# A change to a kernel

A Trainium2 kernel in raw Bass. Each change is traced through the code before it is run; then its result is given, and at the end why.

## The inputs

From the reference program:

~~~python
D_MODEL = 1024
BATCH = 1
SEQ = 256
DEPTH = 4
GRID_W = 64
CTX_LEN = 256
N_MIXERS = 3
Q_BLOCK = 128
ROPE_THETA = 10000.0
EPS = 1e-6
NEG_INF = -1e30
CONV_WIDTH = 3
N_MOD = 6
A_HEADS = 8
A_KV_HEADS = 2
A_HEAD_DIM = D_MODEL // A_HEADS
FILTER_BANDS = 16
FILTER_EMB_DIM = 1 + 2 * FILTER_BANDS
FILTER_WIDTH = 64
FILTER_SIN_FREQ = 1.0
DECAY_TARGET = 1e-2
DECAY_FAST_PCT = 0.3
DECAY_SLOW_PCT = 1.5
C_HEADS = 16
C_KV_HEADS = 2
C_HEAD_DIM = D_MODEL // C_HEADS
WINDOW = 128
D_FF = 2816
N_A = (DEPTH + 2) // 3
N_B = (DEPTH + 1) // 3
N_C = DEPTH // 3
kernel_name = "hybrid_interleaved_dit_ctx_prefix"
_drawn_inputs = setup_inputs
def setup_inputs(seed: int = 0) -> dict:
    key = jax.random.key(seed)
    ks = iter(jax.random.split(key, 40))
    def nrm(shape, scale=1.0):
        return jax.random.normal(next(ks), shape, jnp.float32) * scale
    d = D_MODEL
    a_cols = (A_HEADS + 2 * A_KV_HEADS) * A_HEAD_DIM
    c_cols = (C_HEADS + 2 * C_KV_HEADS) * C_HEAD_DIM
    return {
        'x': nrm((BATCH, SEQ, d)),
        'c': nrm((BATCH, d)),
        'ctx': nrm((BATCH, CTX_LEN, d)),
        'c_ctx': nrm((d,)),
        'mod_w': nrm((DEPTH, d, N_MOD * d), d ** -0.5),
        'mod_b': nrm((DEPTH, N_MOD * d), 0.02),
        'norm_g': 1.0 + nrm((DEPTH, 4, d), 0.05),
        'ffn_w_up': nrm((DEPTH, d, 2 * D_FF), d ** -0.5),
        'ffn_conv_w': nrm((DEPTH, CONV_WIDTH, D_FF), CONV_WIDTH ** -0.5),
        'ffn_conv_b': nrm((DEPTH, D_FF), 0.02),
        'ffn_w_down': nrm((DEPTH, D_FF, d), D_FF ** -0.5),
        'a_w_qkv': nrm((N_A, d, a_cols), d ** -0.5),
        'a_q_gain': 1.0 + nrm((N_A, A_HEAD_DIM), 0.05),
        'a_k_gain': 1.0 + nrm((N_A, A_HEAD_DIM), 0.05),
        'a_w_out': nrm((N_A, A_HEADS * A_HEAD_DIM, d), (A_HEADS * A_HEAD_DIM) ** -0.5),
        'b_w_in': nrm((N_B, d, 3 * d), d ** -0.5),
        'b_b_in': nrm((N_B, 3 * d), 0.02),
        'b_conv_w': nrm((N_B, CONV_WIDTH, 3 * d), CONV_WIDTH ** -0.5),
        'b_conv_b': nrm((N_B, 3 * d), 0.02),
        'b_f_w1': nrm((N_B, FILTER_EMB_DIM, FILTER_WIDTH), FILTER_EMB_DIM ** -0.5),
        'b_f_b1': nrm((N_B, FILTER_WIDTH), 0.1),
        'b_f_w2': nrm((N_B, FILTER_WIDTH, FILTER_WIDTH), FILTER_WIDTH ** -0.5),
        'b_f_b2': nrm((N_B, FILTER_WIDTH), 0.1),
        'b_f_w3': nrm((N_B, FILTER_WIDTH, FILTER_WIDTH), FILTER_WIDTH ** -0.5),
        'b_f_b3': nrm((N_B, FILTER_WIDTH), 0.1),
        'b_f_w4': nrm((N_B, FILTER_WIDTH, 2 * d), FILTER_WIDTH ** -0.5),
        'b_skip': nrm((N_B, d)),
        'b_w_out': nrm((N_B, d, d), d ** -0.5),
        'b_b_out': nrm((N_B, d), 0.02),
        'c_w_qkv': nrm((N_C, d, c_cols), d ** -0.5),
        'c_b_qkv': nrm((N_C, c_cols), 0.02),
        'c_sink': nrm((N_C, C_HEADS)),
        'c_w_out': nrm((N_C, C_HEADS * C_HEAD_DIM, d), (C_HEADS * C_HEAD_DIM) ** -0.5),
        'c_b_out': nrm((N_C, d), 0.02),
    }
def setup_inputs(seed=0):
    import zlib
    import numpy as np
    out = dict(_drawn_inputs(seed))
    spreads = {}
    factors = {'ffn_conv_b': 4.547,
     'a_q_gain': 4.871,
     'a_k_gain': 4.345,
     'b_b_in': 3.776,
     'b_conv_b': 4.085,
     'b_b_out': 23.629,
     'c_b_qkv': 4.864,
     'c_sink': 8.0,
     'c_b_out': 4.963}
    for name, (base, spread) in spreads.items():
        noise = np.random.default_rng([zlib.crc32(name.encode()), seed]).standard_normal(out[name].shape)
        drawn = base * np.exp(spread * noise) if base else spread * noise
        out[name] = jnp.asarray(drawn.astype(out[name].dtype))
    for name, factor in factors.items():
        out[name] = (out[name] * factor).astype(out[name].dtype)
    return out
~~~

## The kernel

This version passes the check below. Parts that the changes do not touch are left out, as marked.

~~~python
import math
from contextlib import ExitStack
import numpy as np
import concourse.bass as bass
from concourse import mybir
F32 = mybir.dt.float32
F32R = mybir.dt.float32r
ALU = mybir.AluOpType
ACT = mybir.ActivationFunctionType
AX = mybir.AxisListType
P = 128
D = 1024
KT = D // P
SEQ = 256
CTX = 256
TOK = SEQ + CTX
DEPTH = 4
GRID_W = 64
DFF = 2816
FM = DFF // P
EPS = 1e-6
TW = 256
A_HEADS, A_KV, A_DH = 8, 2, 128
C_HEADS, C_KV, C_DH = 16, 2, 64
FEMB, FW = 33, 64
NMOD = 6
MB = NMOD * D // TW
NFREQ = 2 * SEQ
KIND = [i % 3 for i in range(DEPTH)]
ROWS = [("norm_g", DEPTH * 4 * KT), ("ffn_conv_w", DEPTH * 3 * FM), ("ffn_conv_b", DEPTH * FM),
        ("mod_b", DEPTH * NMOD * KT), ("c", KT), ("c_ctx", KT), ("a_q_gain", 2), ("a_k_gain", 2),
        ("b_b_in", 3 * KT), ("b_conv_w", 9 * KT), ("b_conv_b", 3 * KT), ("b_skip", KT), ("b_b_out", KT),
        ("c_b_qkv", 10), ("c_b_out", KT)]
ROW0 = {}
_n = 0
for _name, _k in ROWS:
    ROW0[_name] = _n
    _n += _k
NPAR = -(-_n // P)
TILES = []
FIRST = {}
# ... lines 42 to 62 left out
def constants():
# ... lines 64 to 66 left out
        axis = dh // 2
# ... lines 68 to 87 left out
    for kv in range(C_KV):
# ... lines 89 to 91 left out
        mats += [dup, (rot.astype(np.float64) @ dup).astype(f)]
    mask = np.zeros((2, P, TOK), f)
    for b in range(2):
# ... lines 95 to 101 stand in the diff
    ang = (omega[:, None] * bands[None, :]).astype(f)
    z = np.concatenate([t, np.cos(ang), -np.sin(ang)], axis=-1).astype(f)
    out["k_zt"] = np.ascontiguousarray(z.T)
    rates = np.abs(np.linspace(math.log(1e-2) / 0.3, math.log(1e-2) / 1.5, D, dtype=f))
    out["k_decay"] = np.exp(-t * rates[None, :]).astype(f)
# ... lines 107 to 118 left out
    inv_im[0] = 1.0 / NFREQ * np.cos(np.pi * np.arange(SEQ))
    out["k_idft"] = np.concatenate([inv_re, inv_im], axis=0).astype(f)
    return out
def build(nc, a, out):
    es = ExitStack()
# ... lines 124 to 130 stand in the diff
        def place(name, shape, dt=F32, at=None):
            n = -(-4 * math.prod(shape[1:]) // 32) * 32
            off = cur[0] if at is None else at
            if at is None:
                cur[0] += n
                assert cur[0] <= base + 4 * slab_words, (name, cur[0] - base, 4 * slab_words)
            return nc.alloc_sbuf_tensor_at(name, shape, dt, offset=off)
        H = place("h", [P, KT, TOK])
        U_AT = cur[0]
# ... lines 140 to 147 left out
        WL = place("w_lo", [P, 2, KT * TW], F32R)
        SQ_AT = cur[0]
        SQ = place("squares", [P, 2, TOK])
        CV = place("conv", [P, 2, TOK])
        MR = place("mod_raw", [P, 2, 4, TW])
# ... lines 153 to 161 stand in the diff
        small = place("small", [P, 2, 5, 4])
        q_scale = place("q_scale", [P, 2, 4 * A_HEADS])
        sinkb = place("sink", [P, C_HEADS])
# ... lines 165 to 170 stand in the diff
            got, at = [], M0
            for name, shape, off in items:
                at = M0 + off if off is not None else at
                n = 4 * math.prod(shape[1:])
                assert at + n <= M_END, name
                got.append(place(name, shape, at=at))
                at += n
            return got
        OM, TC = region(("o_mixer", [P, KT, TOK], 0), ("normed", [P, KT, TOK], None))
        (QK, KD, VT, RT, RC, SM, PB, PT, XR, PR) = region(
# ... lines 181 to 183 left out
            ("x_rows", [P, 4, D], 4 * (26 * TOK + ROPE_COLS)), ("par_rows", [P, NPAR, P], None))
        (X0, XV, BF, DF, HS, HD, DC, W4, FWT, FBI) = region(
            ("x0", [P, KT, TOK], 0), ("x1v", [P, KT, TOK], None), ("filter_spec", [P, 5, D], None),
            ("dft", [P, 2, 6 * P], None), ("h_sum", [P, 2, D], None), ("h_diff", [P, 2, D], None),
# ... lines 188 to 196 stand in the diff
        cosT, sinT = RC[:, 0:TOK], RC[:, TOK:2 * TOK]
        def rope_mat(m):
            return RC[:, 2 * TOK + m * P:2 * TOK + (m + 1) * P]
        maskT = RC[:, 2 * TOK + 5 * P:ROPE_COLS].rearrange("p (b k) -> p b k", b=2)
        lo4 = es.enter_context(nc.psum_tensor("lo4", [P, 4, 512], F32))
        stat = es.enter_context(nc.psum_tensor("stat", [P, 512], F32))
        modp = es.enter_context(nc.psum_tensor("modp", [P, 512], F32))
        hi2 = es.enter_context(nc.psum_tensor("hi2", [P, 2, 512], F32))
        bank = [lo4[:, 0, :], lo4[:, 1, :], lo4[:, 2, :], lo4[:, 3, :], stat[:, :], modp[:, :], hi2[:, 0, :], hi2[:, 1, :]]
        raw_in = [sem("raw_in0"), sem("raw_in1")]
        hi_ready, lo_ready, tile_done = sem("hi_ready"), sem("lo_ready"), sem("tile_done")
        mod_in = [sem("mod_in0"), sem("mod_in1")]
        mod_step, mod_reduced, mod_final = sem("mod_step"), sem("mod_reduced"), sem("mod_final")
        rows_in, rows_clear, const_in, x_in, tab_in = (sem("rows_in"), sem("rows_clear"), sem("const_in"),
                                                       sem("x_in"), sem("tab_in"))
        start_in = sem("start_in")
        consts_set, par_turned, par_ready, silu_ready = (sem("consts_set"), sem("par_turned"), sem("par_ready"),
                                                         sem("silu_ready"))
        x_turned, h_loaded = sem("x_turned"), sem("h_loaded")
        sq_ready, sq_added, stat_step, root_ready = (sem("sq_ready"), sem("sq_added"), sem("stat_step"),
                                                     sem("root_ready"))
# ... lines 218 to 224 stand in the diff
        mf_ready, mh_ready, ml_ready = sem("mf_ready"), sem("mh_ready"), sem("ml_ready")
        out_turned, out_copied, out_stored = sem("out_turned"), sem("out_copied"), sem("out_stored")
        q_evac, q_sq, q_turned, q_root, q_cos, q_roped = (sem("q_evac"), sem("q_sq"), sem("q_turned"), sem("q_root"),
                                                          sem("q_cos"), sem("q_roped"))
        v_turned, v_ready = sem("v_turned"), sem("v_ready")
        s_ready, s_masked, s_max, s_exp, s_norm = (sem("s_ready"), sem("s_masked"), sem("s_max"), sem("s_exp"),
                                                   sem("s_norm"))
        p_turned, p_ev_lat, p_ev_ctx, pv_done, ao_hi, ao_lo = (sem("p_turned"), sem("p_ev_lat"), sem("p_ev_ctx"),
                                                               sem("pv_done"), sem("ao_hi"), sem("ao_lo"))
        z_evac, z_tap, z_conv = sem("z_evac"), sem("z_tap"), sem("z_conv")
        f_mm, f_arg, f_sin, f_h, f_spec, f_sev = (sem("f_mm"), sem("f_arg"), sem("f_sin"), sem("f_h"), sem("f_spec"),
# ... lines 236 to 241 left out
        def col(name, r, n=1):
            return par[:, ROW0[name] + r:ROW0[name] + r + n]
        ATT = [i for i in range(DEPTH) if KIND[i] != 1]
        EV = {i: 12 if KIND[i] == 0 else 10 for i in ATT}
        HEADS = {i: A_HEADS if KIND[i] == 0 else C_HEADS for i in ATT}
        VCH = {i: 2 if KIND[i] == 0 else 1 for i in ATT}
# ... lines 248 to 281 left out
        SQO, SQH, ROOT = {}, {}, {}
# ... lines 283 to 285 left out
        for k in range(2 * DEPTH):
# ... lines 287 to 294 left out
            na, nm = na + KT - 3, nm + 3
            SUMMED["o", k] = nm
# ... lines 297 to 351 stand in the diff
                name, j, r0, nr, c0, w = TILES[n]
                if n >= 2:
                    sp.wait_ge(lo_ready, n - 1)
                src = a[name][j, r0 * P:(r0 + nr) * P, c0:c0 + w].rearrange("(k p) n -> p k n", p=P)
                sp.dma_start(RAW[:, n % 2, 0:nr * w].rearrange("p (k n) -> p k n", n=w),
                             src).then_inc(raw_in[n % 2], 16)
            def mod(k):
                layer, r = divmod(k, 2 * MB)
                if k >= MOD0 + 2:
# ... lines 361 to 393 stand in the diff
                        mod(x + 2)
            for t in range(2):
                sp.wait_ge(out_copied, 2 * t + 2)
                sp.dma_start(out[0, t * P:t * P + P, :], XR[:, t, :]).then_inc(out_stored, 16)
            sp.wait_ge(out_stored, 32)
        @block.tensor
        def _(pe):
            mm = nc.tensor.matmul
            def reduce_mod(k):
                layer, r = divmod(k, 2 * MB)
                if r % 2 == 0:
                    return
                if r == 1 and layer > 0:
                    pe.wait_ge(mod_final, layer + 1)
                pe.wait_ge(mod_step, 8 * (k - MOD0 + 1))
                for v in range(2):
                    for cc in range(2):
                        at = v * NMOD * KT + (r // 2) * 2 + cc
# ... lines 412 to 417 stand in the diff
                if first and q >= 2:
                    pe.wait_ge(*released(q - 2))
# ... lines 420 to 422 left out
                for k in range(nr):
                    if arrive:
                        arrive(kt0 + k)
                    for m in range(w // P):
                        o = bank[b0 + m][:, s0:N]
                        c = slice(m * P, (m + 1) * P)
                        x, y = hi[:, kt0 + k, s0:N], lo[:, kt0 + k, s0:N]
                        mm(o, h3[:, k, c], x, start=(first and k == 0), stop=False)
                        mm(o, h3[:, k, c], y, start=False, stop=False)
                        ins = mm(o, l3[:, k, c], x, start=False, stop=(last and k == nr - 1))
# ... lines 433 to 438 stand in the diff
                        reduce_mod(x)
            def first_tiles(n, q, sub, widths):
# ... lines 441 to 458 left out
            def u_norm(k):
                for v in range(UV[k]):
                    for c in range(KT):
                        sum_squares(SQH[k] + KT * v + c, bank[6 + v][:, 0:SEQ], c == 0, c == KT - 1)
            pe.wait_ge(const_in, 16)
            pe.wait_ge(rows_in, 16 * N_ROW_DMAS)
            for t in range(NPAR):
                last = nc.tensor.transpose(bank[6 + t // 4][:, (t % 4) * P:(t % 4 + 1) * P], PR[:, t, :], ident)
            last.then_inc(par_turned, 1)
            pe.wait_ge(x_in, 64)
            for c in range(KT):
                if c >= 4:
                    pe.wait_ge(h_loaded, c - 3)
                for t in range(4):
# ... lines 473 to 492 stand in the diff
                if r >= 2:
                    pe.wait_ge(q_roped, g - 1)
# ... lines 495 to 522 left out
            def attention(i):
                G, A = ahead(HEADS, i), KIND[i] == 0
# ... lines 525 to 550 left out
                def turn(h):
# ... lines 552 to 561 left out
                    for kt in range(4):
                        for b in range(2):
                            last = nc.tensor.transpose(bank[kt // 2][:, (kt % 2) * SEQ + b * P:(kt % 2) * SEQ + (b + 1) * P],
                                                       PB[:, h % 2, b, kt * P:(kt + 1) * P], ident)
                    if ctx:
                        for kt in range(2):
                            for b in range(2):
                                last = nc.tensor.transpose(bank[2][:, kt * CTX + b * P:kt * CTX + (b + 1) * P],
                                                           PB[:, h % 2, 2, b * CTX + kt * P:b * CTX + (kt + 1) * P], ident)
                    last.then_inc(p_turned, 1)
                def pv(h):
# ... lines 573 to 577 left out
                    for kt in range(4):
                        last = mm(bank[3][:, 0:SEQ], VT[:, kt, vc:vc + P], PT[:, h % 2, kt // 2, (kt % 2) * SEQ:(kt % 2 + 1) * SEQ],
                                  start=(kt == 0), stop=(kt == 3))
                    if ctx:
                        pe.wait_ge(p_ev_ctx, CTXG(i) + h + 1)
                        for kt in range(2):
                            last = mm(bank[3][:, SEQ:TOK], VT[:, 2 + kt, vc:vc + P], PT[:, h % 2, 2, kt * CTX:(kt + 1) * CTX],
# ... lines 585 to 606 stand in the diff
                        pe.wait_ge(tab_in, TAB_AT[1])
                        pe.wait_ge(mod_final, 3)
                        mm(bank[6][0:FW, 0:SEQ], FWT[0:FEMB, 0:FW], FA[0:FEMB, 0, :], start=True, stop=True).then_inc(f_mm, 1)
# ... lines 610 to 614 left out
                elif t < 7:
# ... lines 616 to 619 left out
                    for d in range(2):
                        ps = slice(FW * d, FW * d + FW)
                        last = mm(bank[6 + d], FA[ps, 1, tt * P:(tt + 1) * P], W4[ps, hf * 512:(hf + 1) * 512],
# ... lines 623 to 636 left out
            def long_conv():
# ... lines 638 to 662 left out
                def inverse(w):
# ... lines 664 to 669 left out
                    for c in range(4):
                        for j in range(4):
                            last = mm(bank[6 + c // 2][:, (c % 2) * SEQ:(c % 2 + 1) * SEQ], YS[:, w % 2, j, c * P:(c + 1) * P],
                                      IF[:, j, :], start=(j == 0), stop=(j == 3))
                    last.then_inc(c_inv, 1)
# ... lines 675 to 677 left out
                for w in range(4):
                    if w < 3:
                        forward(w + 1)
                    inverse(w)
                    if w < 2:
# ... lines 683 to 689 stand in the diff
                    filter_stage(0)
                    filter_stage(1)
# ... lines 692 to 696 left out
                else:
# ... lines 698 to 702 left out
                    turn_q(i, 1)
                    for t in range(2, 6):
# ... lines 705 to 710 stand in the diff
                    G, per = ahead(HEADS, i), HEADS[i] // KT
                    arrive = lambda k, G=G, per=per: pe.wait_ge(ao_lo, G + per * (k + 1))
                n0, q0 = FIRST["out", i], PAIR0["out", i]
# ... lines 714 to 727 left out
            for x in range(4):
                t, g = divmod(x, 2)
                for c in range(4):
                    if t == 0:
                        cc = 4 * g + c
                        pe.wait_ge(h_even if cc % 2 == 0 else h_odd, R0[-1] // 2 + cc // 2 + 1)
                    last = nc.tensor.transpose(bank[x][:, c * P:(c + 1) * P], H[:, 4 * g + c, t * P:(t + 1) * P], ident)
                last.then_inc(out_turned, 1)
        @block.scalar
        def _(act):
            f = nc.scalar.activation
            def hi(n):
                if n >= NT:
                    return
                words = TILES[n][3] * TILES[n][5]
                act.wait_ge(raw_in[n % 2], 16 * (n // 2 + 1))
                if n >= 2:
                    act.wait_ge(tile_done, n - 1)
                f(WH[:, n % 2, 0:words], RAW[:, n % 2, 0:words], ACT.Copy).then_inc(hi_ready, 1)
            def square(s, src, N, **kw):
                if s >= 2:
                    act.wait_ge(*USED[s - 2])
                f(SQ[:, s % 2, 0:N], src, ACT.Square, **kw).then_inc(sq_ready, 1)
            def root(s, src, dst):
                act.wait_ge(stat_step, s)
                f(dst, src, ACT.Sqrt, scale=1.0 / D, bias=eps[:, :]).then_inc(root_ready, 1)
# ... lines 754 to 760 stand in the diff
                        if k == 0:
                            act.wait_ge(h_loaded, c + 1)
                        elif v < OV[k - 1]:
# ... lines 764 to 769 stand in the diff
                    for c in range(KT):
                        act.wait_ge(un_ready, U0[k] + KT * v + c + 1)
                        b = modv[:, v, shift + c:shift + c + 1]
                        if c % 2:
                            f(UH[:, c, s], TC[:, c, s], ACT.Identity, bias=b)
                            f(TC[:, c, s], TC[:, c, s], ACT.Identity, bias=b).then_inc(us_ready, 1)
                        else:
                            f(UH[:, c, s], TC[:, c, s], ACT.Identity, bias=b).then_inc(uh_ready, 1)
            def o_chunks(k, t, q, dst, N, bias, n):
# ... lines 779 to 786 left out
                    o_root(k)
                for m in range(2):
# ... lines 789 to 806 stand in the diff
                def q_norm(r):
                    g = turns_ahead(i) + r
                    act.wait_ge(q_turned, g + 1)
                    if r == 7:
                        nb = NL[i] // P
                        f(q_scale[:, 0, :].rearrange("p (h b) -> p h b", b=4)[:, :, 0:nb],
                          bank[4][:, 0:4 * A_HEADS].rearrange("p (h b) -> p h b", b=4)[:, :, 0:nb], ACT.Sqrt,
                          scale=1.0 / A_DH, bias=eps[:, :]).then_inc(q_root, 1)
                    else:
# ... lines 816 to 821 stand in the diff
                    if A:
                        for m in range(2):
                            c = 2 * t + m
                            N = NL[i] if c < 8 else TOK
                            src = bank[b0 + m][:, 0:N]
                            if c < 10:
# ... lines 828 to 831 left out
                                f(QK[:, c, 0:N], src, ACT.Copy, scale=gain).then_inc(q_evac, 1)
# ... lines 833 to 852 left out
            def attention(i):
                G, A = ahead(HEADS, i), KIND[i] == 0
# ... lines 855 to 945 left out
            for i in range(DEPTH):
                N = NL[i]
# ... lines 948 to 993 left out
        def _(dve):
            tt, ts, stt = nc.vector.tensor_tensor, nc.vector.tensor_scalar, nc.vector.scalar_tensor_tensor
            chained = [0]
            def link(ins):
                chained[0] += 1
                ins.then_inc(dve_chain, 1)
                dve.wait_ge(dve_chain, chained[0])
            def lo(n):
                if n >= NT:
                    return
                words = TILES[n][3] * TILES[n][5]
                dve.wait_ge(hi_ready, n + 1)
                tt(WL[:, n % 2, 0:words], RAW[:, n % 2, 0:words], WH[:, n % 2, 0:words].bitcast(F32),
                   ALU.subtract).then_inc(lo_ready, 1)
            def mod(k):
                dve.wait_ge(mod_in[k % 2], 16 * ((k - MOD0) // 2 + 1))
                if k % 2 == 0 and k >= MOD0 + 4:
# ... lines 1011 to 1017 stand in the diff
                        else:
                            dve.wait_ge(mod_step, 8 * (k - MOD0) + 2 * j + v - 1)
# ... lines 1020 to 1030 stand in the diff
                for v in range(2):
# ... lines 1032 to 1040 stand in the diff
                dve.wait_ge(mod_final, i + 2 if i else part + 1)
            def residual(k, O):
                dve.wait_ge(root_ready, ROOT["o", k] + 1)
                for v in range(OV[k]):
                    s = slice(v * SEQ, (v + 1) * SEQ)
                    link(nc.vector.reciprocal(RMS_O[:, s], RMS_O[:, s]))
                    def scaled(c):
                        stt(TC[:, c, s], O[:, c, s], coef[:, v, 1 + 2 * (k % 2), c:c + 1], RMS_O[:, s], ALU.mult,
                            ALU.mult).then_inc(gated, 1)
                    def add(c):
                        dve.wait_ge(gated, R0[k] + KT * v + c + 1)
                        tt(H[:, c, s], H[:, c, s], TC[:, c, s], ALU.add).then_inc(h_even, 1)
                    for c in range(KT):
                        dve.wait_ge(o_ready, k * KT + c + 1)
                        scaled(c)
                        if c % 2 == 1:
                            add(c - 1)
            def pre_norm(k):
# ... lines 1059 to 1064 stand in the diff
                        stt(TC[:, c, s], H[:, c, s], coef[:, v, 2 * (k % 2), c:c + 1], RMS_H[:, s], ALU.mult,
                            ALU.mult).then_inc(un_ready, 1)
                    def low(c):
# ... lines 1068 to 1075 stand in the diff
                        if c + 2 < KT:
# ... lines 1077 to 1082 stand in the diff
            nc.vector.tensor_copy(par[:, 0:512], bank[6])
# ... lines 1084 to 1092 stand in the diff
                    g = turns_ahead(i) + r
                    N = NL[i] if r < 8 else TOK
                    turned = turned_bank(i, r)[:, 0:N]
# ... lines 1096 to 1121 left out
            def attention(i):
                G, A = ahead(HEADS, i), KIND[i] == 0
# ... lines 1124 to 1179 left out
                for h in range(HEADS[i]):
                    if h + 1 < HEADS[i]:
                        maxima(h + 1)
                    evac(h)
                    if h + 1 < HEADS[i]:
# ... lines 1185 to 1193 stand in the diff
                TWO_PI = 2.0 * math.pi
                C1 = 6.28125
                MAGIC = 1.5 * 2.0 ** 23
                for t in range(12):
                    lo(n0 + t + 2)
                    for m in range(2):
                        c = 2 * t + m
                        if t < 4:
                            cm, dst = c, X0[:, c, :]
                        else:
                            s, isv = divmod(t - 4, 2)
                            cm = (8 + 8 * isv) + 2 * s + m
                            dst = VC[:, m, :] if isv else XV[:, 2 * s + m, :]
# ... lines 1207 to 1209 left out
                        ins = stt(d3[:, :, 0:SEQ - 1], z3[:, :, 1:SEQ], col("b_conv_w", 6 * KT + cm), d3[:, :, 0:SEQ - 1],
# ... lines 1211 to 1282 left out
            for i in range(DEPTH):
                N = NL[i]
                pre_norm(2 * i)
                if KIND[i] == 1:
                    hyena_in()
                    long_conv()
# ... lines 1289 to 1294 stand in the diff
                        lo(n0 + t + 2)
# ... lines 1296 to 1303 stand in the diff
                def halves(x):
                    return x[:, 0:N].rearrange("p (v t) -> p v t", v=V)
                for s in range(FM // 2):
                    lo(n0 + 2 * s + 2)
                    gate = [halves(bank[2 * ((q0 + 2 * s) % 2) + m]) for m in range(2)]
                    conv = [halves(CV[:, m, :]) for m in range(2)]
                    for m in range(2):
                        c = 2 * s + m
                        dve.wait_ge(tap0, i * FM + c + 1)
                        stt(conv[m][:, :, 1:SEQ], gate[m][:, :, 0:SEQ - 1], col("ffn_conv_w", 3 * i * FM + c),
                            conv[m][:, :, 1:SEQ], ALU.mult, ALU.add).then_inc(tap1, 1)
# ... lines 1315 to 1345 left out
        def _(pool):
            tt = nc.gpsimd.tensor_tensor
            nc.gpsimd.memset(PR[:, :, :], 0.0).then_inc(rows_clear, 1)
            def o_squares(k):
                N = NL[k // 2]
# ... lines 1351 to 1358 left out
            def residual(k):
                for v in range(OV[k]):
                    s = slice(v * SEQ, (v + 1) * SEQ)
                    for c in range(1, KT, 2):
                        pool.wait_ge(gated, R0[k] + KT * v + c + 1)
                        tt(H[:, c, s], H[:, c, s], TC[:, c, s], ALU.add).then_inc(h_odd, 1)
                n = FIRST["up", k // 2] + 1 if k % 2 == 0 else FIRST["down", k // 2] + 13
                if n < NT:
                    words = TILES[n][3] * TILES[n][5]
                    pool.wait_ge(hi_ready, n + 1)
                    tt(WL[:, n % 2, 0:words], RAW[:, n % 2, 0:words], WH[:, n % 2, 0:words].bitcast(F32),
                       ALU.subtract).then_inc(lo_ready, 1)
            def pre_norm(k):
                for v in range(UV[k]):
                    s = slice(v * SEQ, (v + 1) * SEQ)
                    for c in range(1, KT, 2):
                        pool.wait_ge(us_ready, (U0[k] + KT * v) // 2 + c // 2 + 1)
                        tt(UL[:, c, s], TC[:, c, s], UH[:, c, s].bitcast(F32), ALU.subtract).then_inc(u_odd, 1)
            def attention_in(i):
                pool.wait_ge(*((tab_in, TAB_AT[i]) if i else (start_in, 32)))
                for r in range(10 if KIND[i] == 0 else 8):
                    N = NL[i] if r < 8 else TOK
# ... lines 1381 to 1428 left out
            for i in range(DEPTH):
                N = NL[i]
# ... lines 1431 to 1439 left out
                residual(2 * i)
                pre_norm(2 * i + 1)
                for c in range(FM):
                    pool.wait_ge(mh_ready, i * FM + c + 1)
# ... lines 1444 to 1451 stand in the diff
def QSUM(i, r):
    return 4 + (r % 2 if i else 0)
# ... lines 1454 to 1476 left out
~~~

## The check

Each version is built for the chip and then run in the instruction-level simulator with its race detector on. The run must end, and the outputs must be finite and agree with the reference within bounds. A version can fail by a data race, a semaphore race, a deadlock, NaN or inf, wrong values, a read of memory that it has not written, or a refusal by the build. The simulator fills memory that was never written with NaN and refuses most reads of bytes that still belong to an earlier tile.

## Change 1, to the kernel above

~~~diff
--- before.py
+++ after.py
@@ -95,7 +95,11 @@
         q = b * P + np.arange(P)[:, None]
         mask[b, :, :SEQ] = np.where(np.abs(np.arange(SEQ)[None, :] - q) <= 128, 0.0, -1e30)
     out["k_rope_c"] = np.concatenate([cos, sin] + mats + [mask[0], mask[1]], axis=1)
-    out["k_ident"] = np.concatenate([np.eye(P, dtype=f), 1.0 - np.eye(P, 1, dtype=f)], axis=1)
+    pick = np.zeros((P, 2), f)
+    for p in range(P):
+        if p % 32 < 2:
+            pick[p, p % 32] = 1.0
+    out["k_ident"] = np.concatenate([np.eye(P, dtype=f), 1.0 - np.eye(P, 1, dtype=f), pick], axis=1)
     t = np.linspace(0.0, 1.0, SEQ, dtype=f)[:, None]
     omega = (f(2.0 * math.pi / SEQ) * np.arange(SEQ, dtype=f)).astype(f)
     bands = np.linspace(1e-4, 15, 16, dtype=f)
@@ -124,7 +128,7 @@
     with es:
         def sem(name):
             return es.enter_context(nc.semaphore(name))
-        slab_words = 54400
+        slab_words = 55200
         es.enter_context(nc.sbuf_tensor("slab", [P, slab_words + 8], F32))
         base = SLAB_AT
         cur = [base]
@@ -153,9 +157,9 @@
         MA_AT = cur[0]
         MA = place("mod_acc", [P, 2, 2, TW])
         par = place("par", [P, NPAR * P])
-        ident_t = place("ident", [P, P + 1])
+        ident_t = place("ident", [P, P + 3])
         ones = place("ones", [P, P])
-        S2 = place("silu_c", [P, 2, KT])
+        S2 = place("silu_c", [P, KT, 32])
         SQA = place("square_sum", [P, TOK])
         modv = place("modv", [P, 2, NMOD * KT])
         coef = place("coef", [P, 2, 4, KT])
@@ -165,6 +169,7 @@
         eps = place("eps", [P, 1])
         ident = ident_t[:, 0:P]
         not_first = ident_t[:, P:P + 1]
+        pick = ident_t[:, P + 1:P + 3]
         OF = place("o_mlp", [P, KT, TOK], at=U_AT)
         RMS_O, RMS_H = CV[:, 0, :], CV[:, 1, :]
         def region(*items):
@@ -188,9 +193,10 @@
             ("decay", [P, 2, D], None), ("f_w4", [P, D], None), ("f_w", [P, 4 * FW], None), ("f_b", [P, 3], None))
         YS, VX, IF = region(("y_spec", [P, 2, 4, 512], 4 * (16 * TOK + 5 * D + 12 * P)),
                             ("x1v_tok", [P, 2, 2, 512], None), ("idft", [P, 4, SEQ], None))
-        MG = [place("mod_group0", [P, KT, 512], at=U_AT), place("mod_group1", [P, KT, 512], at=U_AT + 16 * D)]
-        MG += region(("mod_group2", [P, KT, 512], 0), ("mod_group3", [P, KT, 512], None))
-        (MROW,) = region(("mod_rows", [P, MOD0 // 4 * 512], 4 * (18 * TOK + ROPE_COLS)))
+        MG = [place(f"mod_unit{s}", [P, KT, TW], at=U_AT + 8 * D * s) for s in range(4)]
+        MG += region(*((f"mod_unit{s}", [P, KT, TW], 8 * D * (s - 4)) for s in range(4, 8)))
+        MG += region(*((f"mod_unit{s}", [P, KT, TW], 4 * (20 * TOK + ROPE_COLS) + 8 * D * (s - 8)) for s in range(8, 11)))
+        (MROW,) = region(("mod_rows", [P, 2, TW], 4 * (18 * TOK + ROPE_COLS)))
         FA = place("f_act", [P, 2, SEQ], at=SQ_AT)
         FT = place("f_arg", [P, 2, SEQ], at=SQ_AT + 8 * SEQ)
         VC = place("v_conv", [P, 2, TOK], at=MA_AT)
@@ -218,7 +224,7 @@
         gated, h_even, h_odd = sem("gated"), sem("h_even"), sem("h_odd")
         un_ready, uh_ready, us_ready = sem("un_ready"), sem("uh_ready"), sem("us_ready")
         u_even, u_odd = sem("u_even"), sem("u_odd")
-        group_in = [sem(f"group_in{g}") for g in range(4)]
+        group_in = [sem(f"group_in{g}") for g in range(len(MG))]
         group_done, group_rows, group_cols = sem("group_done"), sem("group_rows"), sem("group_cols")
         o_ready = sem("o_ready")
         tap0, tap1, conv_done, silu_done = sem("tap0"), sem("tap1"), sem("conv_done"), sem("silu_done")
@@ -297,55 +303,40 @@
             ROOT["o", k], nr = nr, nr + 1
         def u_part(k, v, c):
             return u_odd if c % 2 else u_even, (U0[k] + KT * v) // 2 + c // 2 + 1
-        MODS, HEAD_MODS = {}, {}
+        def unit_slot(r):
+            return (r, 16) if r < 8 else (8 + (r - 8) % 3, 16 * ((r - 8) // 3 + 1))
+        UNITS = {t: list(range(4 * t, 4 * t + 4)) for t in range(2, 6)}
+        UNIT_LOADS = {0: [11, 12, 13], 1: [14, 15, 16], 2: [17, 18, 19], 3: [20, 21, 22], 4: [23]}
+        MODS = {}
         k = MOD0
-        for t in range(5):
-            w = 2 if t < 2 else 1
-            MODS[t] = list(range(k, k + w))
-            k += w
-        for h in range(A_HEADS):
-            w = 2 if h < 3 else 1
-            HEAD_MODS[h] = list(range(k, k + w))
-            k += w
         for i in range(DEPTH - 1):
             for t in range(3):
                 MODS[FIRST["out", i] + t] = [k, k + 1]
                 k += 2
             for t in range(FM):
-                w = 2 if i == 0 and t % 2 == 1 and t < 12 else 1
-                MODS[FIRST["up", i] + t] = list(range(k, k + w))
-                k += w
+                MODS[FIRST["up", i] + t] = [k]
+                k += 1
             for t in range(10):
                 MODS[FIRST["down", i] + t] = [k, k + 1]
                 k += 2
             assert k == 2 * MB * (i + 2), k
         def mods_at(n):
             return MODS.get(n, [])
-        MID, END, AFTER_IN = {}, {}, []
+        MID, END = {}, {}
         for n, ks in MODS.items():
             for x in ks:
                 late = x == ks[-1]
-                if n < 6 and n + 1 + late > 5:
-                    AFTER_IN.append(x)
-                elif late and n != FIRST["out", 0] + 2:
+                if late:
                     MID.setdefault(n + 2, []).append(x)
                 else:
                     END.setdefault(n + 1, []).append(x)
         block = es.enter_context(nc.Block())
         @block.sync
         def _(sp):
+            sp.dma_start(ident_t[:, :], a["k_ident"]).then_inc(const_in, 16)
             sp.wait_ge(rows_clear, 1)
-            for name, k in ROWS:
-                src = a[name]
-                flat = src.rearrange({1: "(r q) -> r q", 2: "a (r q) -> (a r) q",
-                                      3: "a b (r q) -> (a b r) q"}[len(src.shape)], q=P)
-                r = 0
-                while r < k:
-                    g = ROW0[name] + r
-                    m = min(k - r, P - g % P)
-                    sp.dma_start(PR[g % P:g % P + m, g // P, :], flat[r:r + m, :]).then_inc(rows_in, 16)
-                    r += m
-            sp.dma_start(ident_t[:, :], a["k_ident"]).then_inc(const_in, 16)
+            for dst, src in row_loads(a, PR)[0::2]:
+                sp.dma_start(dst, src).then_inc(rows_in, 16)
             def raw(n):
                 if n >= NT:
                     return
@@ -361,33 +352,32 @@
                     sp.wait_ge(mod_step, 8 * (k - MOD0 - 1))
                 src = a["mod_w"][layer, (r % 2) * 4 * P:(r % 2) * 4 * P + 4 * P, (r // 2) * TW:(r // 2) * TW + TW]
                 sp.dma_start(MR[:, k % 2, :, :], src.rearrange("(k p) n -> p k n", p=P)).then_inc(mod_in[k % 2], 16)
-            def group(g):
-                if g >= 4:
-                    sp.wait_ge(group_done, g - 3)
-                sp.dma_start(MG[g % 4][:, :, :], a["mod_w"][0, :, g * 512:(g + 1) * 512].rearrange(
-                    "(k p) n -> p k n", p=P)).then_inc(group_in[g % 4], 16)
-            group(0)
-            group(1)
+            def unit(r):
+                if r >= 11:
+                    sp.wait_ge(group_done, r - 2)
+                s = unit_slot(r)[0]
+                sp.dma_start(MG[s][:, :, :], a["mod_w"][0, :, r * TW:(r + 1) * TW].rearrange(
+                    "(k p) n -> p k n", p=P)).then_inc(group_in[s], 16)
             for t in range(4):
                 src = a["x"] if t < 2 else a["ctx"]
                 sp.dma_start(XR[:, t, :], src[0, (t % 2) * P:(t % 2) * P + P, :]).then_inc(x_in, 16)
-            group(2)
-            group(3)
-            raw(0)
-            raw(1)
-            for g in range(4, MOD0 // 4):
-                group(g)
-            mod(MOD0)
-            mod(MOD0 + 1)
+            for r in range(8):
+                unit(r)
+                if r in (3, 5):
+                    raw(r // 2 - 1)
             sp.dma_start(RC[:, 0:2 * TOK + P], a["k_rope_a"]).then_inc(start_in, 16)
             sp.dma_start(sinkb[:, :], a["c_sink"].broadcast_to([P, C_HEADS])).then_inc(start_in, 16)
+            sp.wait_ge(x_turned, KT)
+            for r in range(8, 11):
+                unit(r)
             raw(2)
             raw(3)
             for n in range(NT):
+                for r in UNIT_LOADS.get(n, []):
+                    unit(r)
                 if n == FIRST["out", 0]:
-                    for h in range(A_HEADS):
-                        for x in HEAD_MODS[h]:
-                            mod(x + 2)
+                    mod(MOD0)
+                    mod(MOD0 + 1)
                 raw(n + 4)
                 for x in mods_at(n):
                     if x + 2 < 2 * MB * DEPTH:
@@ -412,6 +402,27 @@
                         last = mm(modp[:, at:at + 1], MA[:, k // 2 % 2, v, cc * P:(cc + 1) * P], ones[:, 0:1],
                                   start=True, stop=True)
                 last.then_inc(mod_reduced, 1)
+            turning = []
+            def unit_rows(r):
+                s, loaded = unit_slot(r)
+                pe.wait_ge(group_in[s], loaded)
+                if r > 0:
+                    pe.wait_ge(group_rows, r)
+                for k in range(KT):
+                    j = 32 * (k % 4)
+                    last = mm(modp[j:j + 32, TW:2 * TW], S2[:, k, :], MG[s][:, k, :], start=(k < 4), stop=(k >= 4))
+                last.then_inc(group_done, 1)
+                turning.append(r)
+            def unit_cols():
+                if not turning:
+                    return
+                r = turning.pop()
+                pe.wait_ge(group_rows, r + 1)
+                for cc in range(2):
+                    c = 2 * r + cc
+                    last = mm(modp[:, c:c + NMOD * KT + 1:NMOD * KT], MROW[:, r % 2, cc * P:(cc + 1) * P], pick,
+                              start=True, stop=True)
+                last.then_inc(group_cols, 1)
             def tile(n, q, N, hi, lo, first, last, kt0=0, arrive=None, s0=0, done=True):
                 nr, w = TILES[n][3], TILES[n][5]
                 b0 = 2 * (q % 2)
@@ -433,6 +444,9 @@
                     if done and k == nr // 2 - 1:
                         for x in MID.get(n, []):
                             reduce_mod(x)
+                    if n in UNITS and k % 2 == 1:
+                        unit_cols()
+                        unit_rows(UNITS[n][k // 2])
                 if done:
                     ins.then_inc(tile_done, 1)
                     for x in END.get(n, []):
@@ -473,20 +487,12 @@
                     last = nc.tensor.transpose(bank[c % 4][:, t * P:(t + 1) * P], XR[:, t, c * P:(c + 1) * P], ident)
                 last.then_inc(x_turned, 1)
             pe.wait_ge(consts_set, 1)
+            pe.wait_ge(par_ready, 2)
+            u_norm(0)
             pe.wait_ge(silu_ready, 1)
-            for g in range(MOD0 // 4):
-                pe.wait_ge(group_in[g % 4], 16 * (g // 4 + 1))
-                pe.wait_ge(h_loaded, KT)
-                if g >= 4:
-                    pe.wait_ge(group_rows, g - 3)
-                for k in range(KT):
-                    last = mm(bank[g % 4][0:2, :], S2[:, :, k], MG[g % 4][:, k, :], start=(k == 0), stop=(k == KT - 1))
-                last.then_inc(group_done, 1)
-            pe.wait_ge(group_rows, MOD0 // 4)
-            for c in range(2 * MOD0 // 2):
-                last = mm(modp[:, c:c + NMOD * KT + 1:NMOD * KT], MROW[0:2, c * P:(c + 1) * P], ident[0:2, 0:2],
-                          start=True, stop=True)
-            last.then_inc(group_cols, 1)
+            for r in range(8):
+                unit_rows(r)
+                unit_cols()
             def turn_q(i, r):
                 g = turns_ahead(i) + r
                 N = NL[i] if r < 8 else TOK
@@ -585,22 +591,13 @@
                                       start=(kt == 0), stop=(kt == 1))
                     last.then_inc(pv_done, 1)
                 scores(0)
-                if i == 0:
-                    for x in AFTER_IN:
-                        reduce_mod(x)
                 for h in range(HEADS[i]):
                     if h + 1 < HEADS[i]:
                         scores(h + 1)
                     turn(h)
                     if h > 0:
                         pv(h - 1)
-                        if i == 0:
-                            for x in HEAD_MODS[h - 1]:
-                                reduce_mod(x)
                 pv(HEADS[i] - 1)
-                if i == 0:
-                    for x in HEAD_MODS[HEADS[i] - 1]:
-                        reduce_mod(x)
             def filter_stage(t):
                 if t < 3:
                     if t == 0:
@@ -683,7 +680,8 @@
                         turn(w + 2)
             for i in range(DEPTH):
                 N = NL[i]
-                u_norm(2 * i)
+                if i > 0:
+                    u_norm(2 * i)
                 n0, q0 = FIRST["in", i], PAIR0["in", i]
                 if KIND[i] == 1:
                     first_tiles(n0, q0, 2 * i, (TOK, TOK))
@@ -705,6 +703,7 @@
                         tile(n0 + t, q0 + t, TOK if t >= 4 else N, UH, UL, True, True)
                         turn_q(i, 2 * t - 2)
                         turn_q(i, 2 * t - 1)
+                    unit_cols()
                     for j in range(VCH[i]):
                         turn_v(i, j)
                     attention(i)
@@ -754,7 +753,7 @@
             def o_root(k):
                 N = NL[k // 2]
                 root(SUMMED["o", k], bank[4][:, 0:N], RMS_O[:, 0:N])
-            def pre_norm(k):
+            def norm_sums(k):
                 for v in range(UV[k]):
                     s = slice(v * SEQ, (v + 1) * SEQ)
                     for c in range(KT):
@@ -764,6 +763,14 @@
                             act.wait_ge(h_even if c % 2 == 0 else h_odd, R0[k - 1] // 2 + (KT // 2) * v + c // 2 + 1)
                         square(SQH[k] + KT * v + c, H[:, c, s], SEQ)
                     root(SUMMED["h", k, v], bank[6 + v][:, 0:SEQ], RMS_H[:, s])
+            def unit_row(r):
+                act.wait_ge(group_done, r + 1)
+                if r >= 2:
+                    act.wait_ge(group_cols, r - 1)
+                f(MROW[:, r % 2, :], modp[:, TW:2 * TW], ACT.Copy).then_inc(group_rows, 1)
+            def pre_norm(k):
+                if k > 0:
+                    norm_sums(k)
                 shift = 3 * KT * (k % 2)
                 for v in range(UV[k]):
                     s = slice(v * SEQ, (v + 1) * SEQ)
@@ -789,18 +796,21 @@
                     f(dst[:, 2 * t + m, 0:N], bank[2 * (q % 2) + m][:, 0:N], fn, **arg(m)).then_inc(o_ready, 1)
                 if t == 3:
                     hi(n)
+            act.wait_ge(rows_clear, 1)
+            for dst, src in row_loads(a, PR)[1::2]:
+                act.dma_start(dst, src).then_inc(rows_in, 16)
             act.wait_ge(par_ready, 2)
             act.wait_ge(consts_set, 1)
-            f(S2[:, 0, :], col("c", 0, KT), ACT.Silu)
-            f(S2[:, 1, :], col("c_ctx", 0, KT), ACT.Silu).then_inc(silu_ready, 1)
+            f(S2[:, :, 0], col("c", 0, KT), ACT.Silu)
+            f(S2[:, :, 1], col("c_ctx", 0, KT), ACT.Silu).then_inc(silu_ready, 1)
             for c in range(KT):
                 act.wait_ge(x_turned, c + 1)
                 f(H[:, c, :], bank[c % 4], ACT.Copy).then_inc(h_loaded, 1)
-            hi(0)
-            hi(1)
-            for g in range(MOD0 // 4):
-                act.wait_ge(group_done, g + 1)
-                f(MROW[0:2, g * 512:(g + 1) * 512], bank[g % 4][0:2, :], ACT.Copy).then_inc(group_rows, 1)
+            norm_sums(0)
+            for r in range(8):
+                unit_row(r)
+                if r in (3, 5):
+                    hi(r // 2 - 1)
             def attention_in(i):
                 n0, q0, A = FIRST["in", i], PAIR0["in", i], KIND[i] == 0
                 E = ahead(EV, i)
@@ -816,6 +826,8 @@
                         f(CV[:, r % 2, :], bank[QSUM(i, r)], ACT.Sqrt, scale=1.0 / A_DH,
                           bias=eps[:, :]).then_inc(q_root, 1)
                 for t in range(6):
+                    for r in UNITS.get(n0 + t, []):
+                        unit_row(r)
                     act.wait_ge(tile_done, n0 + t + 1)
                     hi(n0 + t + 2)
                     b0 = 2 * ((q0 + t) % 2)
@@ -1011,7 +1023,7 @@
                     dve.wait_ge(mod_reduced, (k - MOD0) // 2 - 1)
                 for j in range(4):
                     for v in range(2):
-                        s = S2[:, v, 4 * (k % 2) + j:4 * (k % 2) + j + 1]
+                        s = S2[:, 4 * (k % 2) + j, v:v + 1]
                         acc = MA[:, k // 2 % 2, v, :]
                         if j == 0 and k % 2 == 0:
                             ts(acc, MR[:, k % 2, j, :], s, None, ALU.mult).then_inc(mod_step, 1)
@@ -1020,11 +1032,11 @@
                             stt(acc, MR[:, k % 2, j, :], s, acc, ALU.mult, ALU.add).then_inc(mod_step, 1)
             def finish_mod(i, part):
                 W = NMOD * KT
-                c0, c1 = (0, W) if i else ((0, 3 * KT), (3 * KT, W))[part]
-                if i or part:
+                c0, c1 = (0, W) if i else ((0, 2 * KT), (2 * KT, W))[part]
+                if i:
                     dve.wait_ge(mod_reduced, MB * (i + 1) - MOD0 // 2)
                 else:
-                    dve.wait_ge(group_cols, 1)
+                    dve.wait_ge(group_cols, (8, MB)[part])
                 for v in range(2):
                     ins = tt(modv[:, v, c0:c1], modp[:, v * W + c0:v * W + c1], col("mod_b", i * W + c0, c1 - c0), ALU.add)
                 link(ins)
@@ -1032,9 +1044,9 @@
                     g = [col("norm_g", (4 * i + n) * KT, KT) for n in range(4)]
                     m = [modv[:, v, j * KT:(j + 1) * KT] for j in range(NMOD)]
                     if c0 == 0:
-                        stt(coef[:, v, 0, :], m[1], 1.0, g[0], ALU.add, ALU.mult)
-                        ins = tt(coef[:, v, 1, :], m[2], g[1], ALU.mult)
+                        ins = stt(coef[:, v, 0, :], m[1], 1.0, g[0], ALU.add, ALU.mult)
                     if c1 == W:
+                        tt(coef[:, v, 1, :], m[2], g[1], ALU.mult)
                         stt(coef[:, v, 2, :], m[4], 1.0, g[2], ALU.add, ALU.mult)
                         ins = tt(coef[:, v, 3, :], m[5], g[3], ALU.mult)
                 ins.then_inc(mod_final, 1)
@@ -1059,6 +1071,13 @@
                 shift = 3 * KT * (k % 2)
                 if k > 0:
                     dve.wait_ge(h_odd, (R0[k - 1] + KT * OV[k - 1]) // 2)
+                else:
+                    for v in range(2):
+                        dve.wait_ge(root_ready, ROOT["h", k, v] + 1)
+                        link(nc.vector.reciprocal(RMS_H[:, v * SEQ:(v + 1) * SEQ], RMS_H[:, v * SEQ:(v + 1) * SEQ]))
+                    lo(0)
+                    lo(1)
+                    finish_mod(0, 0)
                 for v in range(UV[k]):
                     s = slice(v * SEQ, (v + 1) * SEQ)
                     def scaled(c):
@@ -1068,8 +1087,9 @@
                         dve.wait_ge(uh_ready, (U0[k] + KT * v) // 2 + c // 2 + 1)
                         stt(UL[:, c, s], TC[:, c, s], modv[:, v, shift + c:shift + c + 1], UH[:, c, s].bitcast(F32),
                             ALU.add, ALU.subtract).then_inc(u_even, 1)
-                    dve.wait_ge(root_ready, ROOT["h", k, v] + 1)
-                    link(nc.vector.reciprocal(RMS_H[:, s], RMS_H[:, s]))
+                    if k > 0:
+                        dve.wait_ge(root_ready, ROOT["h", k, v] + 1)
+                        link(nc.vector.reciprocal(RMS_H[:, s], RMS_H[:, s]))
                     scaled(0)
                     scaled(1)
                     for c in range(0, KT, 2):
@@ -1077,6 +1097,7 @@
                             scaled(c + 2)
                             scaled(c + 3)
                         low(c)
+            nc.vector.memset(S2[:, :, :], 0.0)
             nc.vector.memset(eps[:, :], EPS)
             nc.vector.memset(ones[:, :], 1.0).then_inc(consts_set, 1)
             dve.wait_ge(par_turned, 1)
@@ -1084,9 +1105,6 @@
             nc.vector.tensor_copy(par[:, 512:NPAR * P], bank[7][:, 0:NPAR * P - 512]).then_inc(par_ready, 2)
             dve.wait_ge(silu_ready, 1)
             dve.wait_ge(par_ready, 2)
-            lo(0)
-            lo(1)
-            finish_mod(0, 0)
             dve.wait_ge(h_loaded, KT)
             def rope(i, t):
                 for r in (2 * t, 2 * t + 1):
@@ -1185,9 +1203,6 @@
                         normalise(h + 1)
                     if h > 0:
                         o_lo(h - 1)
-                    if i == 0:
-                        for x in HEAD_MODS[h]:
-                            mod(x)
                 o_lo(HEADS[i] - 1)
             def hyena_in():
                 n0 = FIRST["in", 1]
@@ -1289,6 +1304,8 @@
                 else:
                     attention_in(i)
                     attention(i)
+                    if i == 0:
+                        finish_mod(0, 1)
                 n0 = FIRST["out", i]
                 for t in range(4):
                     if t < 3:
@@ -1296,8 +1313,6 @@
                     for k in mods_at(n0 + t):
                         mod(k)
                 residual(2 * i, OM)
-                if i == 0:
-                    finish_mod(0, 1)
                 pre_norm(2 * i + 1)
                 n0, q0 = FIRST["up", i], PAIR0["up", i]
                 V = N // SEQ
@@ -1444,8 +1459,21 @@
                     tt(ML[:, c, 0:N], CV[:, c % 2, 0:N], MH[:, c, 0:N].bitcast(F32), ALU.subtract).then_inc(ml_ready, 1)
                 o_squares(2 * i + 1)
                 residual(2 * i + 1)
+def row_loads(a, rows):
+    loads = []
+    for name, k in ROWS:
+        src = a[name]
+        flat = src.rearrange({1: "(r q) -> r q", 2: "a (r q) -> (a r) q",
+                              3: "a b (r q) -> (a b r) q"}[len(src.shape)], q=P)
+        r = 0
+        while r < k:
+            g = ROW0[name] + r
+            m = min(k - r, P - g % P)
+            loads.append((rows[g % P:g % P + m, g // P, :], flat[r:r + m, :]))
+            r += m
+    return loads
 SLAB_AT = 8320
-MOD0 = 24
+MOD0 = 48
 ROPE_COLS = 2 * TOK + 5 * P + 2 * TOK
 N_ROW_DMAS = sum((ROW0[name] + k - 1) // P - ROW0[name] // P + 1 for name, k in ROWS)
 TAB_AT = {1: 16 * 13, 2: 16 * 15, 3: 16 * 16}
~~~

### Trace

1. Hunks in order.
 - `k_ident` gains the two-column `pick`; `ident_t` is P+3 wide.
 - The slab is 55200 words.
 - `S2` becomes `[P, KT, 32]`.
 - `MG` becomes 11 units of `[P, KT, 256]`; `MROW` becomes `[P, 2, TW]`; `group_in` has 11 semaphores.
 - `HEAD_MODS`/`AFTER_IN` go, `UNITS`/`UNIT_LOADS` come, `MODS` is recounted and `MID`/`END` simplified.
 - SP: `k_ident` first, half the row loads, `unit(r)`, the `x_turned` wait, `mod(MOD0)` at `FIRST["out", 0]`.
 - PE: `unit_rows`, `unit_cols`, calls inside `tile`, `u_norm(0)` early, head reductions removed.
 - ACT: `norm_sums`, `unit_row`, the other half of the row loads.
 - DVE: `S2` indexing, the `finish_mod` split at 2*KT, early reciprocals and `lo`, the `S2` memset, `finish_mod(0, 1)` after attention.
 - `row_loads` is new and MOD0 is 48.

2. Space. The slab takes (55200+8)*4 = 220832 bytes; from 8320 it ends at 229152, and 224 KiB is 229376, leaving 224 bytes. The old slab, (54400+8)*4 = 217632 bytes, already exceeded 208 KiB, so that figure is not what binds. `ident` rounds to 544 bytes before and after (516, 524). `S2` grows from 64 to 1024 bytes, 960 inside the added 3200. The last unit ends at 51712+24576 = 76288 in the M region, below the end of `x_rows` at 80384. It fits on the printed lines.

3. Can unit loads overwrite live bytes? Slots 0..3 fill U_AT..+32768. Slots 4..7 fill M 0..32768, where `TC` sits at 16384..32768. DVE writes `TC` only after `finish_mod(0, 0)` waits `group_cols` 8, so after units 0..7 were read. ACT writes `UH` after `un_ready`, later still. Slots 8..10 at 51712..76288 overlap `x_rows` from 64000; `sp.wait_ge(x_turned, KT)` stands before them. `MROW` at 47616..49664 keeps its old start. The sizes of SM, PB and PT are on left-out lines, but attention scores come after PE's final `unit_cols()`, so writes driven by `s_ready` follow every unit read.

4. Unit arithmetic. In `unit_rows`, k=0..7 writes partitions 32*(k%4)..+32 with start for k<4, so each quadrant gets one start and one accumulation. The Trainium skill's PSUM page says the first matmul clears bits over the bank in the quadrants written, data untouched; quadrants are independent, so k=1 does not spoil k=0. Column results already complete only lose bits. Rows 32q+2..32q+31 get zeros from the memset of `S2`, so ACT reads 128 written rows. `pick[p, p%32]` then sums rows 0,32,64,96 into column c and rows 1,33,65,97 into c+48. That is the full contraction for both vectors. Column tile starts 0/32/64/96 are legal.

5. `S2` ordering. The memset precedes the `ones` memset that increments `consts_set` on the same in-order DVE queue; ACT waits `consts_set` 1 before Silu, and PE waits `silu_ready`. The `mod` read `S2[:, 4*(k%2)+j, v:v+1]` names the same chunk as before.

6. The first eight units. PE for r=0: wait `group_in`, rows, `group_done` 1; `unit_cols` waits `group_rows` 1, then `group_cols` 1. ACT for r=2 waits `group_done` 3 and `group_cols` 1, which frees `MROW[0]`. r=7 gives `group_cols` 8. Does PE write bank 5 while ACT reads it? Rows r+1 follow cols r, which waited for ACT's copy, so no. DVE's read in `finish_mod(0, 0)` meets no PE write, because tile 0 needs `UH`, which depends on that DVE work.

7. Early norm. `u_norm(0)` writes banks 6 and 7, which hold the transposed parameters; the new `pe.wait_ge(par_ready, 2)` covers the DVE copies. The removed `h_loaded` wait on PE guarded banks 0..3: ACT squares follow all eight `h_loaded` copies in its queue, and PE's norm sums consume the squares before any tile. DVE reciprocals wait both roots. `lo(0)` needs `hi_ready` 1, issued after `unit_row(3)`, which needs nothing from DVE after `par_ready`. That wait closes.

8. Deadlock around SP. At n=0, `unit(11)`, `unit(12)`, `unit(13)` wait `group_done` 9, 10, 11, produced in PE tile 2. Raw tiles 2 and 3 were issued already, so tile 2 runs; its fourth unit, 11, needs only `group_done` 9. At n=1, `unit(16)` waits 14, in tile 3; raw(4) was issued at n=0. At n=2, `unit(19)` waits 17, unit 16 in tile 4. At n=4, `unit(23)` waits 21, in tile 5, whose raw came at n=1. Slot waits agree: r=8 gives slot 8 at 16, r=11 slot 8 at 32, r=23 slot 8 at 96. Each slot has one load in flight.

9. ACT in `attention_in(0)`. At t=2 it waits `group_done` 9 before `tile_done` 3. PE tile 2 needs `hi(2)` and the evacuation of tile 0, both from t=0. Between tiles 2 and 3 PE runs turns 2 and 3, needing at most two heads roped. The placement of `q_norm` is left out, but its old `tile_done` wait at the same iteration already demanded the same PE progress. PE stops inside the tile for `group_rows` only, which the same ACT iteration supplies.

10. Bank 5 in layer 0: `QSUM(0, r)` is 4, and the old schedule also kept `modp` live through these tiles and attention. `finish_mod(0, 1)` waits `group_cols` 24 = MB; 8 + 16 calls, the last outside the tiles, supply it. It reads columns 16..47 of each vector. `coef[..., 1, :]` needs m[2], chunks 16..23, computed in part 1 before `residual(0)`. PE's first layer-1 reduction waits `mod_final` 2.

11. Streamed mods: 6+22+20 = 48 per layer, so the assert gives 96, 144, 192. DVE `mod(52)` at out+2 waits `mod_reduced` 1, pair 48/49, reduced in `MID` of out+2 after `mod_step` 16. `mod(56)` at up+2 waits 3, pair 52/53, in `MID` of up+0, where layers 1 and 2 also put theirs. SP `mod(50)` waits 8, reached at out+0. `finish_mod(1)` waits 48-24 = 24 pairs, all of layer 1.

12. Row loads: the even and odd lists together cover every load, both queues wait `rows_clear`, and PE waits the full total, which no partial set can meet.

13. Weighing. The riskiest access is the rows/cols traffic in bank 5 beside ACT and DVE reads, closed by `pe.wait_ge(group_rows, r + 1)` and `group_cols` 8 and 24. The slim slab margin and the left-out region sizes remain. No fault followed from any step, so a pass is forecast.

Verdict before the run: it passes the check (chance of passing: 80 in 100).

### Result

The version passed the check. It also gave the right result on a Trainium2 chip.

## Why change 1 passed

A near version deadlocked:

~~~text
DeadlockException: Deadlock detected!
simulate(): machine quiescent with 6 timeline(s) still parked — deadlock:
  Core 0: PE waits for DVE, DVE waits for ACT, ACT waits for PE.
  Core 0: PE is stuck at I-2082 (EventSemaphore, just before kernel.py:402): mod_final (Sem109) is 1 and must be >= 2. DVE I-16021 (TensorTensor, kernel.py:1051) would add 1, but comes 26 instructions after I-15978, where DVE is stuck; 3 more instructions would add to it.
[cut]
~~~

From that version to this one:

~~~diff
--- before.py
+++ after.py
@@ -1305,4 +1305,6 @@
                     attention_in(i)
                     attention(i)
+                    if i == 0:
+                        finish_mod(0, 1)
                 n0 = FIRST["out", i]
                 for t in range(4):
@@ -1311,6 +1313,4 @@
                     for k in mods_at(n0 + t):
                         mod(k)
-                if i == 0:
-                    finish_mod(0, 1)
                 residual(2 * i, OM)
                 pre_norm(2 * i + 1)
~~~

The break could come most easily at the order on DVE of `finish_mod(0, 1)` against the layer-0 output tiles. The rule is in the code: `reduce_mod(49)` has r = 1 and layer = 1, so PE executes `pe.wait_ge(mod_final, layer + 1)`, a wait for 2. `MODS` puts 48 and 49 at output tile 0, and `MID` puts that reduction in the middle of output tile 2.

In the passing version `finish_mod(0, 1)` follows `attention(i)`, before the `lo` and `mod` calls of the output-tile loop. It waits `group_cols` 24, which PE completes before attention, so `mod_final` reaches 2 in time.

The near version issued it after the t loop. The message shows PE stuck with `mod_final` 1, needing 2, and DVE stuck 26 instructions before the increment. The chain DVE, ACT, PE fits this reading: at t = 2 DVE likely waits in `lo(n0 + 4)` for `hi_ready`; ACT's `hi(n0 + 4)` waits `tile_done` n0 + 3; PE cannot finish tile n0 + 2. The message does not name the DVE wait. Even past it, `mod(52)` would wait `mod_reduced` 1, which the same PE stop withholds (not run).

The trace in hindsight. Steps 10 and 11 decide it, but only in pieces. Step 10 records that the first layer-1 reduction waits `mod_final` 2; step 11 places it "in `MID` of out+2 after `mod_step` 16" without joining that wait to the new place of `finish_mod(0, 1)`, the line that keeps the kernel alive.

Step 9 is false in "PE stops inside the tile for `group_rows` only": `unit_rows` first waits `group_in[s]`, fed by SP, whose `unit(11)` waits `group_done` 9. Step 8's counts close that wait.

Steps 3 and 9 rested partly on left-out lines, the SM, PB and PT sizes and the place of `q_norm`; the passes in the simulator and on the chip settle both, and the 224-byte slab margin of step 2.

To carry over. When streamed reductions share an accumulator bank with an earlier result, find the first reduction that waits for that result to be read out. Check that the reading engine issues the read before any of its own waits that depend on the tile holding the reduction.
